# A change to a kernel

A Trainium2 kernel in Tile for eight cores. Each change is traced through the code before it is run; then its result is given, and at the end why.

## The inputs

From the reference program:

~~~python
D_MODEL = 1024
BATCH = 1
SEQ = 1024
DEPTH = 1
HEAD_DIM = 64
ATTN_HEADS = 8
ATTN_KV_HEADS = 2
ATTN_GROUP = ATTN_HEADS // ATTN_KV_HEADS
WINDOW = 128
ATTN_WIDTH = ATTN_HEADS * HEAD_DIM
ATTN_KV_WIDTH = ATTN_KV_HEADS * HEAD_DIM
RET_HEADS = 4
RET_HEAD_DIM = 128
RET_WIDTH = RET_HEADS * RET_HEAD_DIM
RET_CHUNK = 128
PEER_HEADS = 8
PEER_N_KEYS = 128
PEER_N_EXPERTS = PEER_N_KEYS * PEER_N_KEYS
PEER_QUERY_DIM = 256
PEER_HALF_DIM = PEER_QUERY_DIM // 2
PEER_TOPK = 16
PEER_BLOCK = 128
DEEPNORM_ALPHA = (2 * DEPTH) ** 0.25
DEEPNORM_BETA = (8 * DEPTH) ** -0.25
LN_EPS = 1e-5
GN_EPS = 1e-5
IN_SPLITS = (ATTN_WIDTH, ATTN_KV_WIDTH, ATTN_KV_WIDTH, RET_WIDTH, RET_WIDTH, RET_WIDTH, RET_WIDTH, D_MODEL, D_MODEL)
IN_WIDTH = sum(IN_SPLITS)
V_COLUMN_GROUPS = (2, 5)
kernel_name = "hybrid_swa_retention_peer_deepnorm"
_drawn_inputs = setup_float32
def setup_float32(seed: int = 0) -> dict:
    key = jax.random.key(0)
    ks = jax.random.split(key, 16)
    f32 = jnp.float32
    def normal(k, shape, scale):
        return jax.random.normal(k, shape, f32) * scale
    col_scale = np.concatenate([np.full((w,), DEEPNORM_BETA if i in V_COLUMN_GROUPS else 1.0, np.float32)
                                for i, w in enumerate(IN_SPLITS)])
    return {
        "x": normal(ks[0], (BATCH, SEQ, D_MODEL), 1.0),
        "w_in": normal(ks[1], (DEPTH, D_MODEL, IN_WIDTH), D_MODEL ** -0.5) * jnp.asarray(col_scale),
        "attn_sinks": normal(ks[2], (DEPTH, ATTN_HEADS), 0.5),
        "ret_gn_gain": 1.0 + normal(ks[3], (DEPTH, RET_WIDTH), 0.02),
        "w_attn_branch": normal(ks[4], (DEPTH, ATTN_WIDTH, D_MODEL), DEEPNORM_BETA * ATTN_WIDTH ** -0.5),
        "w_ret_branch": normal(ks[5], (DEPTH, RET_WIDTH, D_MODEL), DEEPNORM_BETA * RET_WIDTH ** -0.5),
        "w_out": normal(ks[6], (DEPTH, D_MODEL, D_MODEL), DEEPNORM_BETA * D_MODEL ** -0.5),
        "ln_mix_gain": 1.0 + normal(ks[7], (DEPTH, D_MODEL), 0.02),
        "ln_mix_bias": normal(ks[8], (DEPTH, D_MODEL), 0.02),
        "w_peer_query": normal(ks[9], (DEPTH, D_MODEL, PEER_HEADS * PEER_QUERY_DIM), D_MODEL ** -0.5),
        "peer_sub_keys": normal(ks[10], (DEPTH, 2, PEER_N_KEYS, PEER_HALF_DIM), PEER_HALF_DIM ** -0.5),
        "peer_down": normal(ks[11], (DEPTH, PEER_N_EXPERTS, D_MODEL), D_MODEL ** -0.5),
        "peer_up": normal(ks[12], (DEPTH, PEER_N_EXPERTS, D_MODEL), DEEPNORM_BETA),
        "ln_ffn_gain": 1.0 + normal(ks[13], (DEPTH, D_MODEL), 0.02),
        "ln_ffn_bias": normal(ks[14], (DEPTH, D_MODEL), 0.02),
    }
def setup_float32(seed=0):
    import zlib
    import numpy as np
    out = dict(_drawn_inputs(seed))
    spreads = {}
    factors = {'attn_sinks': 4.683, 'ret_gn_gain': 5.16, 'ln_ffn_gain': 2.741, 'ln_ffn_bias': 2.873}
    for name, (base, spread) in spreads.items():
        noise = np.random.default_rng([zlib.crc32(name.encode()), seed]).standard_normal(out[name].shape)
        drawn = base * np.exp(spread * noise) if base else spread * noise
        out[name] = __import__('jax').numpy.asarray(drawn.astype(out[name].dtype))
    for name, factor in factors.items():
        out[name] = (out[name] * factor).astype(out[name].dtype)
    return out
def setup_inputs():
    return {k: jnp.asarray(v).astype(jnp.bfloat16) for k, v in setup_float32(0).items()}
~~~

## The kernel

This version passes the check below. Parts that the changes do not touch are left out, as marked.

~~~python
import contextlib
import ml_dtypes
import numpy as np
import concourse.bass as bass
import concourse.tile as tile
from concourse import mybir
AF = mybir.ActivationFunctionType
ALU = mybir.AluOpType
AX = mybir.AxisListType
BF = mybir.dt.bfloat16
FH = mybir.dt.float16
F32 = mybir.dt.float32
U32 = mybir.dt.uint32
GRP = [list(range(8))]
ALPHA = 2.0 ** 0.25
EPS = 1e-5
def input_shard_spec():
    return {}
def _tables():
    h = np.arange(4, dtype=np.float64)
    lg = np.log1p(-(2.0 ** (-5.0 - h)))
    pos = np.arange(128, dtype=np.float64)
# ... lines 23 to 46 left out
def kernel(tc, ins, outs):
# ... lines 48 to 61 left out
    NH = 3
    NS = 2
    NC = 8 - NH
    ND = 8 - NS
# ... lines 66 to 69 left out
    V, S, G, T, D = nc.vector, nc.scalar, nc.gpsimd, nc.tensor, nc.sync
    with tc.sbuf_pool(name="c", bufs=1) as gp, \
         tc.tile_pool(name="dr", bufs=1, space=bass.MemoryType.DRAM) as dp, \
         tc.psum_pool(name="pq", bufs=1) as pq, \
         tc.manual_schedule(), contextlib.ExitStack() as es:
        es1 = contextlib.ExitStack()
        cp = es1.enter_context(tc.sbuf_pool(name="p1", bufs=1))
        def ps(dt=F32, shape=(128, 512)):
            return pq.tile(list(shape), dt, name="ps", tag="ps", bufs=7)
        ident = gp.tile([128, 128], BF, name="ident")
        xall = cp.tile([128, 8, 1024], BF, name="xall", tag="w16")
# ... lines 81 to 84 left out
        winA = cp.tile([128, 8, 352], BF, name="winA", tag="winA")
# ... lines 86 to 89 left out
        xp = cp.tile([128, 1024], BF, name="xp", tag="xp")
        D.dma_start(out=xp[:], in_=x_d[0, bass.ds(prev * 128, 128), :])
        wkv = cp.tile([128, 8, 256], BF, name="wkv", tag="wkv")
        D.dma_start(out=wkv[:], in_=win[:, :, 512:768])
        winB = cp.tile([128, 8, 256], BF, name="winB", tag="wB")
        D.dma_start(out=winB[:], in_=win[:, :, bass.ds(pid * 256 + 2816, 256)])
        identh = gp.tile([128, 128], FH, name="identh")
        D.dma_start(out=identh[:], in_=t_idh[:, :])
        tab3 = cp.tile([128, 3, 512], FH, name="tab3")
        D.dma_start(out=tab3[:], in_=t_tab[:, :, :, :].rearrange("p a h t -> p a (h t)"))
        nd = cp.tile([128, 256], BF, name="nd")
        D.dma_start(out=nd[:], in_=t_nd[bass.ds(pid, 1), :, :].rearrange("a p f -> (a p) f"))
        wts = cp.tile([128, 7, 4], FH, name="wts")
        D.dma_start(out=wts[:].rearrange("p m h -> p (m h)"), in_=t_w[bass.ds(pid, 1), :, :].rearrange("a p f -> (a p) f"))
        sink = cp.tile([128, 8], BF, name="sink")
        D.dma_start(out=sink[:], in_=ins["attn_sinks"][0:1, :].to_broadcast([128, 8]))
        gng = cp.tile([128, 512], BF, name="gng")
        D.dma_start(out=gng[:], in_=ins["ret_gn_gain"][0:1, :].to_broadcast([128, 512]))
        xc = cp.tile([128, 1024], BF, name="xc")
        D.dma_start(out=xc[:], in_=x_d[0, bass.ds(pid * 128, 128), :])
        lgr = cp.tile([16, 128], BF, name="lgr")
        D.dma_start(out=lgr[0:8, :], in_=ins["ln_mix_gain"][0].rearrange("(k p) -> k p", p=128))
        D.dma_start(out=lgr[8:16, :], in_=ins["ln_mix_bias"][0].rearrange("(k p) -> k p", p=128))
        sub = cp.tile([128, 2, 128], BF, name="sub")
        D.dma_start(out=sub[:], in_=ins["peer_sub_keys"][0].rearrange("a n d -> n a d"))
        wab = cp.tile([128, 4, 1024], BF, name="wab")
        D.dma_start(out=wab[:], in_=ins["w_attn_branch"][0].rearrange("(k p) n -> p k n", p=128))
        mhalf = gp.tile([128, 8], F32, name="mhalf")
        V.memset(mhalf[:], -0.5)
        hsA = cp.tile([128, 8, 352], FH, name="hsA", tag="hsA")
        hsB = cp.tile([128, 8, 256], FH, name="hsB")
        hA = cp.tile([128, 8, 352], FH, name="hA")
        hB = cp.tile([128, 8, 256], FH, name="hB")
        ckv = cp.tile([128, 512], BF, name="ckv")
        ckva = cp.tile([128, 8, 512], BF, name="ckva", tag="ckva")
        x1T = gp.tile([128, 8, 128], FH, name="x1T")
        x1A = gp.tile([128, 8, 8, 128], FH, name="x1A", tag="x16")
        with tc.collective(replica_groups=GRP, shared_outs=[hA[:], hB[:], ckva[:], x1A[:]], sems=4) as cc:
            xT = gp.tile([128, 8, 1024], BF, name="xT", tag="xT16")
            def tx(b):
                pt = ps(BF, (128, 8, 128))
                for k in range(8):
                    T.transpose(pt[:, k, :], xall[:, b, k * 128:(k + 1) * 128], ident[:])
                V.tensor_copy(xT[:, :, b * 128:(b + 1) * 128], pt[:])
            def mm_pe(b):
                p = ps()
                for k in range(8):
                    T.matmul(p[:, :256], xT[:, k, b * 128:(b + 1) * 128], winB[:, k, :], start=(k == 0), stop=(k == 7))
                return p
            def mm_b(b, eng):
                eng(hsB[:, b, :], mm_pe(b)[:, :256])
# ... lines 141 to 153 left out
            wrb = cp.tile([128, 4, 1024], BF, name="wrb")
# ... lines 155 to 158 left out
            idS = cp.tile([128, 8, 128], BF, name="idS")
            for h in range(8):
                V.tensor_scalar(idS[:, h, :], ident[:], 2.0 ** (-(h + 1)), None, op0=ALU.mult)
            nsk = cp.tile([128, 8], F32, name="nsk")
            V.tensor_scalar(nsk[:], sink[:], -1.0, None, op0=ALU.mult)
            xpT = cp.tile([128, 8, 128], BF, name="xpT")
# ... lines 165 to 169 left out
            kaT = cp.tile([128, 256], FH, name="kaT")
            vp = cp.tile([128, 128], FH, name="vp")
# ... lines 172 to 182 left out
            lgc = cp.tile([128, 16], F32, name="lgc")
            skT = gp.tile([128, 2, 128], BF, name="skT")
# ... lines 185 to 187 left out
            qv = cp.tile([128, 4, 2, 64], FH, name="qv")
            V.tensor_copy(qv[:], fa[:, 0:512].rearrange("p (g m d) -> p m g d", g=2, m=4))
            kdec = cp.tile([128, 512], FH, name="kdec")
            V.tensor_tensor(kdec[:], fa[:, 1280:1792], tab3[:, 1, :], op=ALU.mult)
            vr = fa[:, 1792:2304]
            pt = ps(FH, (128, 8, 128))
            for m in range(4):
                T.transpose(pt[:, m, :], qv[:, m].rearrange("p g d -> p (g d)"), identh[:])
            T.transpose(pt[:, 4, :], fa[:, 512:640], identh[:])
            qaT = cp.tile([128, 4, 128], FH, name="qaT")
            S.mul(qaT[:], pt[:, 0:4, :], 0.125)
            pc = ps()
            for h in range(4):
                T.matmul(pc[:, h * 128:(h + 1) * 128], kdec[:, h * 128:(h + 1) * 128], vr[:, h * 128:(h + 1) * 128], start=True, stop=True)
            V.tensor_copy(ckv[:].rearrange("p (e h) -> p h e", h=4), pc[:].rearrange("p (h e) -> p h e", h=4))
            V.tensor_copy(kaT[:, 128:256], pt[:, 4, :])
# ... lines 204 to 206 left out
            wo = cp.tile([128, 8, 1024], BF, name="wo", tag="w16")
# ... lines 208 to 211 left out
            wqt = [gp.tile([128, 1, 2048], BF, name="wq%d" % q, tag="w4%d" % q) for q in range(4)]
            wqt += [gp.tile([128, 2, 2048], BF, name="wq%d" % q, tag="w8%d" % q) for q in range(2)]
            wq = [t[:, q, :] for t in wqt for q in range(t.shape[1])]
            def load_wq(ks):
                for k in ks:
                    D.dma_start(out=wq[k], in_=ins["w_peer_query"][0, k * 128:(k + 1) * 128, :])
# ... lines 218 to 223 left out
            qrT = cp.tile([128, 4, 128], FH, name="qrT")
            V.tensor_scalar(qrT[:], ptr[:, 0:4, :], 128.0 ** -0.5, None, op0=ALU.mult)
            krT = cp.tile([128, 4, 128], FH, name="krT")
            S.copy(krT[:], ptr[:, 4:8, :])
            fg = cp.tile([128, 512], F32, name="fg")
            G.tensor_tensor(fg[:], fa[:, 2304:2816], gng[:], op=ALU.mult)
            mx = cp.tile([128, 8], F32, name="mx")
            nmx = cp.tile([128, 8], F32, name="nmx")
            pr = cp.tile([128, 8, 256], FH, name="pr", tag="pr")
            sums = cp.tile([128, 8], F32, name="sums")
# ... lines 234 to 255 left out
            esk = cp.tile([128, 8], F32, name="esk")
            V.tensor_tensor(esk[:], nmx[:], nsk[:], op=ALU.subtract)
            S.activation(esk[:], esk[:], AF.Exp)
            tg = cp.tile([128, 512], FH, name="tg")
# ... lines 260 to 263 left out
            qrD = cp.tile([128, 4, 128], FH, name="qrD")
# ... lines 265 to 268 left out
            rP = cp.tile([128, 4, 128], FH, name="rP")
# ... lines 270 to 272 left out
            prT = cp.tile([128, 16, 128], FH, name="prT", tag="winA")
            gsil = cp.tile([128, 512], F32, name="gsil")
            pro = [ps(), ps()]
            def tr_pr(q4):
                p = ps(FH, (128, 8, 128))
                for j in range(8):
                    hd, s = (q4 * 8 + j) // 2, j % 2
                    T.transpose(p[:, j, :], pr[:, hd, s * 128:(s + 1) * 128], identh[:])
                S.copy(prT[:, q4 * 8:(q4 + 1) * 8, :], p[:])
# ... lines 282 to 285 left out
            for h in range(4):
                T.matmul(po(h), rP[:, h, :], vr[:, h * 128:(h + 1) * 128], start=True, stop=False)
                for m in range(7):
                    T.matmul(po(h), qrD[:, h, :], ckv4[:, m, :, h], start=False, stop=(m == 6))
            st = cp.tile([128, 4, 6], F32, name="st")
            mv = cp.tile([128, 4, 2], F32, name="mv")
            rstd = cp.tile([128, 4], F32, name="rstd")
            rn = cp.tile([128, 512], F32, name="rn")
            ret = cp.tile([128, 512], FH, name="ret")
# ... lines 295 to 304 left out
            rsum = cp.tile([128, 8], F32, name="rsum")
# ... lines 306 to 323 left out
            dst0 = cp.tile([128, 4, 1024], BF, name="dst0", tag="ckva")
# ... lines 325 to 327 left out
            lng = cp.tile([128, 1024], BF, name="lng")
            D.dma_start(out=lng[:], in_=ins["ln_mix_gain"][0:1, :].to_broadcast([128, 1024]))
            lnb = cp.tile([128, 1024], BF, name="lnb")
            D.dma_start(out=lnb[:], in_=ins["ln_mix_bias"][0:1, :].to_broadcast([128, 1024]))
            pos = gp.tile([128, 240], U32, name="pos")
            D.dma_start(out=pos[:], in_=t_pos[0:1, :].to_broadcast([128, 240]))
            attn = cp.tile([128, 8, 64], FH, name="attn")
            V.tensor_tensor(attn[:], pav[:].rearrange("p (h d) -> p h d", h=8),
                            rsum[:].unsqueeze(2).to_broadcast([128, 8, 64]), op=ALU.mult)
            aT = cp.tile([128, 8, 128], FH, name="aT")
            af = attn[:].rearrange("p h d -> p (h d)")
            th = cp.tile([128, 2, 1024], FH, name="th", tag="pr")
            tab = cp.tile([128, 2, 1024], FH, name="tab", tag="hsA")
            dwa = gp.tile([128, 8, 8, 128], BF, name="dwa", tag="xT16")
            dwT = [dwa[:, q] for q in range(8)]
            def trans_pe(src, tag="ps"):
                p = pq.tile([128, 8, 128], BF, name=tag, tag=tag, bufs=1 if tag == "sp" else 7)
                for k in range(8):
                    T.transpose(p[:, k, :], src[:, k * 128:(k + 1) * 128], ident[:])
                return p
            def trans(i, src, tag="ps"):
                S.copy(dwT[i], trans_pe(src, tag)[:])
            pa, pb = [ps(), ps()], [ps(), ps()]
            def branch(p, w, c0, hf):
                for c in range(4):
                    T.matmul(p[hf][:], aT[:, c0 + c, :], w[:, c, hf * 512:(hf + 1) * 512], start=(c == 0), stop=(c == 3))
# ... lines 354 to 371 left out
            mg = cp.tile([128, 1024], FH, name="mg")
            mgT = cp.tile([128, 8, 128], FH, name="mgT")
# ... lines 374 to 393 left out
            z1 = cp.tile([128, 1024], F32, name="z1", tag="wB")
            s6 = cp.tile([128, 4, 6], F32, name="s6")
# ... lines 396 to 399 left out
            m2 = cp.tile([128, 2], F32, name="m2")
            V.bn_aggr(m2[:], s6[:])
            r1 = cp.tile([128, 1], F32, name="r1")
            V.tensor_scalar(r1[:], m2[:, 1:2], EPS, None, op0=ALU.add)
            G.tensor_tensor(r1[:], r1[:], mhalf[:, 0:1], op=ALU.pow)
            nb = cp.tile([128, 1], F32, name="nb")
            V.scalar_tensor_tensor(nb[:], m2[:, 0:1], -1.0, r1[:], op0=ALU.mult, op1=ALU.mult)
            x1n = cp.tile([128, 1024], FH, name="x1n")
# ... lines 408 to 420 left out
        x1h = gp.tile([128, 1024], FH, name="x1h")
        G.tensor_tensor(x1h[:], x1n[:], lng[:], op=ALU.mult)
        G.tensor_tensor(x1h[:], x1h[:], lnb[:], op=ALU.add)
        blk = gp.tile([128, 128], F32, name="blk")
        gb2 = gp.tile([128, 2, 128], BF, name="gb2")
        sel = gp.tile([128, 24], FH, name="sel")
        x1p = gp.tile([128, 8, 128], FH, name="x1p")
        pk3 = gp.tile([128, 3, 8, 16], FH, name="pk3")
        pT = gp.tile([128, 3, 128], FH, name="pT")
        x1d = dp.tile([128, 1024], FH, name="x1d")
        qT = cp.tile([128, 16, 128], FH, name="qT", tag="wkv")
        hs_ = gp.tile([128, 16, 128], F32, name="hs_", tag="hs")
        def query(h):
            p = ps()
            for j in range(2):
                for k in range(8):
                    T.matmul(p[:, j * 128:(j + 1) * 128], wq[k][:, (h * 2 + j) * 128:(h * 2 + j + 1) * 128], x1T[:, k, :],
                             start=(k == 0), stop=(k == 7))
            S.copy(qT[:, h * 2:h * 2 + 2, :], p[:, 0:256].rearrange("p (a t) -> p a t", a=2))
        def score(h):
            p = ps()
            for j in range(2):
                T.matmul(p[:, j * 128:(j + 1) * 128], qT[:, h * 2 + j, :], skT[:, j, :], start=True, stop=True)
            V.scalar_tensor_tensor(hs_[:, h * 2:h * 2 + 2, :].bitcast(U32), p[:, 0:256].rearrange("p (a t) -> p a t", a=2).bitcast(U32),
                                   0xFFFFFF80, pos[:, 0:128].unsqueeze(1).to_broadcast([128, 2, 128]),
                                   op0=ALU.bitwise_and, op1=ALU.bitwise_or)
        hv = gp.tile([128, 16, 16], F32, name="hv")
        def top16(rows, vals):
            for r, v in zip(rows, vals):
                V.max(v[:, 0:8], r)
            for r, v in zip(rows, vals):
                V.match_replace(r, v[:, 0:8], r, -3e38)
            for r, v in zip(rows, vals):
                V.max(v[:, 8:16], r)
        def top_half(h):
            top16([hs_[:, h * 2 + u, :] for u in range(2)], [hv[:, h * 2 + u, :] for u in range(2)])
# ... lines 457 to 474 left out
        dwT += [t[:, q] for t in [gp.tile([128, 2, 8, 128], BF, name="dwT%d" % q, tag="w4%d" % q) for q in range(4)] for q in range(2)]
        es1.close()
        p2 = es.enter_context(tc.sbuf_pool(name="p2", bufs=1, reuse_waits="tile"))
        io = p2.tile([128, 128, 16], FH, name="io")
        act = p2.tile([128, 16, NC, 128], FH, name="act")
        uw = p2.tile([128, 16, 1024], BF, name="uw")
        grv = [p2.tile([128, 8, 256], FH, name="grv%d" % c) for c in range(ND)]
        yrv = [p2.tile([128, 8, 128], BF, name="yrv%d" % c, tag="yrv", bufs=ND) for c in range(ND)]
        orb = p2.tile([128, 8, 256], BF, name="orb")
        orw = [orb[(c - ND) * 64:(c - ND + 1) * 64] for c in range(ND, 8)]
        orv = [t[0:64].bitcast(BF) for t in grv] + orw
        es3 = contextlib.ExitStack()
        p3 = es3.enter_context(tc.sbuf_pool(name="p3", bufs=1, reuse_waits="tile"))
        dst = []
        def load_down(q):
            t = p3.tile([128, 2, 1024], BF, name="dst%d" % q, tag="dst", bufs=3)
            D.dma_start(out=t[:], in_=dsrc[:, bass.ds(pid * 16 + 4 + q * 2, 2), :])
            dst.append(t)
        for q in range(3):
            load_down(q)
        def down(i, mid=None):
            for hf in range(2):
                if hf and mid:
                    mid()
                p = ps()
                for k in range(8):
                    T.matmul(p[:, 0:64 * NC], dwT[i][:, k, :], x1A[:, hf * 4:(hf + 1) * 4, k, 0:16 * NC],
                             start=(k == 0), stop=(k == 7))
                S.activation(act[:, i].rearrange("p c (r t) -> p r c t", r=8)[:, hf * 4:hf * 4 + 4],
                             p[:, 0:64 * NC].rearrange("p (r c t) -> p r c t", r=4, c=NC), AF.Gelu)
        hi = p3.tile([128, 16, 16], U32, name="hi")
        cand = p3.tile([128, 8, 112], F32, name="cand")
# ... lines 507 to 523 left out
        eiA = p2.tile([128, NH, 16], U32, name="eiA")
        gcA = p2.tile([128, NH, 16], F32, name="gcA")
        eiF = p3.tile([128, NH, 16], F32, name="eiF")
        pick = p3.tile([128, 2, NH, 8, 16], FH, name="pick")
# ... lines 528 to 531 left out
        def own_head(o, p, cs):
            n = cs.stop - cs.start
            t = p3.tile([128, NH, 8, 16], F32, name="own", tag="own")
            V.tensor_tensor(t[:, cs], p[:, cs.start * 128:cs.stop * 128].rearrange("p (c h k) -> p c h k", c=n, h=8),
                            sel[:, 0:8].unsqueeze(1).unsqueeze(3).to_broadcast([128, n, 8, 16]), op=ALU.mult)
            r = o if o is gcA else eiF
            V.tensor_reduce(r[:, cs], t[:, cs].rearrange("p c h k -> p c k h"), axis=AX.X, op=ALU.add)
            if r is eiF:
                V.tensor_copy(o[:, cs], r[:, cs])
        def pick_index():
            p = ps()
            for c in range(NH):
                for a in range(2):
                    T.matmul(p[:, c * 128:(c + 1) * 128], pick[:, 1 - a, c].rearrange("p h t -> p (h t)"), hk(a),
                             start=(a == 0), stop=(a == 1))
            own_head(eiA, p, slice(0, 1))
            own_head(eiA, p, slice(1, NH))
        def pick_gate():
            p = ps()
            for c in range(NH):
                T.matmul(p[:, c * 128:(c + 1) * 128], pick[:, 0, c].rearrange("p h t -> p (h t)"), hk(2), start=True, stop=True)
            own_head(gcA, p, slice(0, NH))
        def step(i, mid=None):
            if i < 6:
                trans(4 + 2 * i, dst[i][:, 0, :])
                trans(5 + 2 * i, dst[i][:, 1, :])
                if i + 3 < 6:
                    load_down(i + 3)
            down(i, mid)
        tv = p3.tile([128, 8, 16], F32, name="tv")
        for h in range(0, 8, 2):
            top16([cand[:, h + u, :] for u in range(2)], [tv[:, h + u, :] for u in range(2)])
        gt = p3.tile([128, 8, 16], F32, name="gt")
        step(0)
        hie = gp.tile([128, 16, 16, 16], FH, name="hie", tag="hs")
# ... lines 567 to 571 left out
        def load_up(b4):
            D.dma_start(out=uw[:, b4 * 4:(b4 + 1) * 4, :], in_=usrc[:, b4 * 4:(b4 + 1) * 4, :])
        for b4 in range(4):
            load_up(b4)
        ab = p3.tile([128, 2, 128], U32, name="ab")
        tif = tv[:].rearrange("p h k -> p (h k)").bitcast(U32)
        V.tensor_scalar(ab[:, 0, :], tif, 4, 15, op0=ALU.logical_shift_right, op1=ALU.bitwise_and)
        V.tensor_scalar(ab[:, 1, :], tif, 15, None, op0=ALU.bitwise_and)
        abh = p3.tile([128, 2, 8, 16], FH, name="abh")
        V.tensor_copy(abh[:].rearrange("p a h k -> p a (h k)"), ab[:])
        oh = gp.tile([128, 16, 16, 16], FH, name="oh", tag="w80")
        abk = abh[:].rearrange("p a h k -> p (a h) k")
        for rs in (slice(0, 4), slice(4, 16)):
            V.tensor_tensor(oh[:, rs], abk[:, rs].unsqueeze(2).to_broadcast([128, rs.stop - rs.start, 16, 16]),
                            io[:, 0:16, :].unsqueeze(1).to_broadcast([128, rs.stop - rs.start, 16, 16]), op=ALU.is_equal)
        V.tensor_tensor(gt[:], tv[:], tv[:, :, 0:1].to_broadcast([128, 8, 16]), op=ALU.subtract)
        step(3)
        S.activation(gt[:], gt[:], AF.Tanh, scale=0.5)
        G.tensor_tensor(oh[:, 0:4], oh[:, 0:4], hie[:, 0:4], op=ALU.mult)
        V.tensor_tensor(oh[:, 4:16], oh[:, 4:16], hie[:, 4:16], op=ALU.mult)
        for w in (8, 4, 2):
            V.tensor_tensor(oh[:, :, 0:w, :], oh[:, :, 0:w, :], oh[:, :, w:2 * w, :], op=ALU.add)
        V.tensor_tensor(pk3[:, 0:2].rearrange("p a h k -> p (a h) k"), oh[:, :, 0, :], oh[:, :, 1, :], op=ALU.add)
        step(4)
        step(5, pick_index)
        gbuf = {}
        ring = []
        def gather(c, k, up_row):
            t = ring.pop(0)
            G.indirect_dma_start(out=t, out_offset=None, in_=ins["peer_up" if up_row else "peer_down"][0],
                                 in_offset=bass.IndirectOffsetOnAxis(ap=eiA[:, c - NC, k:k + 1], axis=0))
            if up_row:
                rows.append((c, k, t, slot[0]))
            else:
                gbuf[c, k] = t
        rows = []
        def more(tag, n=4):
            t = gp.tile([128, n, 1024], BF, name="gring_" + tag, tag=tag)
            ring.extend(t[:, q, :] for q in range(n))
        todo = [(c, k) for c in range(NC, 8) for k in range(16)]
        gq = [(c, k, False) for c, k in todo] + [(c, k, True) for c in range(ND, 8) for k in range(16)]
        slot = [-1]
        def feed(n):
            for _ in range(n):
                if gq and ring:
                    gather(*gq.pop(0))
        more("hs")
        feed(4)
        gq_ = p3.tile([128, 8, 16], F32, name="gq_")
        V.tensor_scalar(gq_[:], gt[:], -1.0, 1.0, op0=ALU.mult, op1=ALU.add)
        V.reciprocal(gq_[:], gq_[:])
        V.scalar_tensor_tensor(gt[:], gt[:], 1.0, gq_[:], op0=ALU.add, op1=ALU.mult)
        gs = p3.tile([128, 8], F32, name="gs")
        V.tensor_reduce(gs[:], gt[:], axis=AX.X, op=ALU.add)
        V.reciprocal(gs[:], gs[:])
        V.tensor_tensor(gt[:], gt[:], gs[:].unsqueeze(2).to_broadcast([128, 8, 16]), op=ALU.mult)
        V.tensor_copy(pk3[:, 2], gt[:])
        step(6)
        step(7)
        pick_gate()
        pt = ps(FH, (128, 8, 128))
        for a in range(3):
            T.transpose(pt[:, a, :], pk3[:, a].rearrange("p h k -> p (h k)"), identh[:])
        V.tensor_copy(pT[:], pt[:, 0:3, :])
        es3.close()
        p4 = es.enter_context(tc.sbuf_pool(name="p4", bufs=1, reuse_waits="tile"))
        with tc.collective(replica_groups=GRP, shared_outs=[t[:] for t in grv + yrv + [orb]], sems=24) as cc:
            xr, gc, acc = {}, {}, {}
            for c in range(NC, 8):
                gc[c] = gcA[:, c - NC, :]
                cs = slice(c * 16, (c + 1) * 16)
                xr[c] = p4.tile([128, 1024], FH, name="xr%d" % c, tag="xr", bufs=2)
                D.dma_start(out=xr[c][:], in_=x1d[cs, :].unsqueeze(0).to_broadcast([8, 16, 1024]))
                acc[c] = p4.tile([128, 16], F32, name="acc%d" % c)
                V.memset(acc[c][:], 0.0)
            wd, spb, last = {}, {}, {}
            zrow = p4.tile([1, 128], FH, name="zrow")
            V.memset(zrow[:], 0.0)
            def spread(c):
                V.tensor_tensor(gl[c][:], gl[c][:], gc[c], op=ALU.mult)
                wd[c] = p4.tile([128, 16, 16], FH, name="wd%d" % c)
                V.tensor_tensor(wd[c][:], gl[c][:].unsqueeze(2).to_broadcast([128, 16, 16]),
                                sel[:, 8:24].unsqueeze(1).to_broadcast([128, 16, 16]), op=ALU.mult)
            def sparse_up(c, k, t):
                if k == 0:
                    spb[c] = pq.tile([128, 512], F32, name="sp", tag="sp", bufs=1)
                    T.matmul(spb[c][:, 0:128], identh[0:1, :], zrow[:], start=True, stop=False)
                for j in range(8):
                    T.matmul(spb[c][:, j * 16:(j + 1) * 16], t[:, j * 128:(j + 1) * 128], wd[c][:, k, :],
                             start=False, stop=(k == 15 and j == 7))
                ring.append(t)
                if k == 15:
                    ysb[c] = p4.tile([128, 128], FH, name="ysb", tag="ysb", bufs=1)
                    S.copy(ysb[c][:].rearrange("p (t j) -> p j t", j=8), spb.pop(c)[:, 0:128].rearrange("p (j t) -> p j t", j=8))
                    fs[c] = slot[0] + 1
            ysb, fs = {}, {c: 2 * c + 2 + (c < 3 or c == 5) for c in range(ND)}
            HOLD = 10
            def sparse(lag):
                n = 0
                while rows and n < 6 and len(rows) + len(gq) > HOLD and rows[0][3] <= slot[0] - lag and rows[0][0] in wd and done[rows[0][0]] + 2 <= slot[0]:
                    c, k, t, _ = rows.pop(0)
                    sparse_up(c, k, t)
                    n += 1
            def dot(c, k):
                t = gbuf.pop((c, k))
                ring.append(t)
                pd = p4.tile([128, 1024], FH, name="pd", tag="pd", bufs=3)
                if k % 8 == 7:
                    V.scalar_tensor_tensor(pd[:], t, 1.0, xr[c][:], op0=ALU.mult, op1=ALU.mult, accum_out=acc[c][:, k:k + 1])
                else:
                    V.tensor_tensor(pd[:], t, xr[c][:], op=ALU.mult)
                    S.activation(pd[:], pd[:], AF.Copy, accum_out=acc[c][:, k:k + 1])
            gl, Ls, pw = {}, {}, {}
            def weigh_gelu(c):
                gl[c] = p4.tile([128, 16], F32, name="gl", tag="gl", bufs=2)
                S.activation(gl[c][:], acc[c][:], AF.Gelu)
            def weigh_mask(c):
                V.tensor_tensor(gl[c][:], gl[c][:], gc[c], op=ALU.mult)
                Ls[c] = p4.tile([128, 8, 16], FH, name="L", tag="L", bufs=2)
                V.tensor_tensor(Ls[c][:], gl[c][:].unsqueeze(1).to_broadcast([128, 8, 16]),
                                sel[:, 0:8].unsqueeze(2).to_broadcast([128, 8, 16]), op=ALU.mult)
            def weigh_mm(c):
                pw[c] = ps()
                T.matmul(pw[c][:, 0:16], Ls.pop(c)[:].rearrange("p h k -> p (h k)"), sel[:, 8:24], start=True, stop=True)
            def weigh_put(c):
                V.tensor_copy(pT[:, 2, c * 16:(c + 1) * 16], pw.pop(c)[:, 0:16])
            AB = {}
            At = gp.tile([128, 2, 128, 16], FH, name="At", tag="w80")
            Bt = gp.tile([128, 2, 128, 16], FH, name="Bt", tag="w81")
            def onehot(c):
                A, B = At[:, c % 2], Bt[:, c % 2]
                ts_ = slice(c * 16, (c + 1) * 16)
                bc = lambda a: pT[:, a, ts_].unsqueeze(1).to_broadcast([128, 128, 16])
                V.tensor_tensor(A, io[:], bc(0), op=ALU.is_equal)
                V.tensor_tensor(A, A, bc(2), op=ALU.mult)
                V.tensor_tensor(B, io[:], bc(1), op=ALU.is_equal)
                AB[c] = (A, B)
            def gates(c):
                A, B = AB.pop(c)
                gs_ = p4.tile([128, 8, 16, 16], FH, name="gs_", tag="gs_", bufs=2)
                gv = gs_[:].rearrange("p r i t -> p (r i) t")
                for t4 in range(4):
                    p = ps()
                    for j in range(4):
                        t = t4 * 4 + j
                        T.matmul(p[:, j * 128:(j + 1) * 128], B[:, :, t], A[:, :, t], start=True, stop=True)
                    if c < NC:
                        S.copy(gv[:, :, t4 * 4:(t4 + 1) * 4], p[:].rearrange("p (t i) -> p i t", t=4))
                    else:
                        S.copy(gs_[:, :, t4 * 4:(t4 + 1) * 4, :], p[:].rearrange("p (t r i) -> p r t i", t=4, r=8))
                cc.remote_dma_broadcast_einops(grv[c][:], gs_[:].rearrange("p r i t -> p r (i t)"),
                                               remote_sem=cc.sems[c], rearrange="R p S x -> S p R x")
                cc.wait_inc(cc.sems[c], 16, acquire=[grv[c][:]])
            def mult(c, i0=0, i1=16):
                a = act[:, i0:i1, c, :].rearrange("p i (r t) -> p i r t", r=8)
                g = grv[c][:].rearrange("p r (i t) -> p i r t", i=16)[:, i0:i1]
                V.tensor_tensor(a, a, g, op=ALU.mult)
            ups = {}
            def fin_all(qs):
                for q in qs:
                    fin_mean(q)
                for q in qs:
                    fin_norm(q)
                    if slot[0] < 10 or q >= ND:
                        late.append(q)
                    else:
                        fin_out(q)
            def up(c, dh, mid):
                if dh == 0:
                    ups[c] = p4.tile([128, 1024], BF, name="part", tag="part", bufs=2)
                part = ups[c]
                n = 256 if c == ND - 1 and dh else 512
                w = lambda i: act[:, i, c, :] if c < NC else grv[c][:].rearrange("p r (t i) -> p (r t) i", i=16)[:, :, i]
                for d0 in range(dh * 512, dh * 512 + 512, n):
                    p = ps()
                    for i in range(16):
                        if i == 6 and c == 5 and n == 512 or i == 12 and d0 == 512 and n == 256:
                            fin_all(mid)
                        T.matmul(p[:, 0:n], w(i), uw[:, i, d0:d0 + n], start=(i == 0), stop=(i == 15))
                    (S.copy if dh == 0 or d0 > 512 else V.tensor_copy)(part[:, d0:d0 + n], p[:, 0:n])
                if dh:
                    cc.remote_dma_broadcast_einops(yrv[c][:], part[:], remote_sem=cc.sems[8 + c],
                                                   rearrange="R (S t) (c f) -> S (t c) R f", sizes=dict(c=8))
                    cc.wait_inc(cc.sems[8 + c], 16, acquire=[yrv[c][:]])
                if c < 5:
                    fin_all(mid)
            fin, late = {}, []
            def fin_sum(c):
                if c >= ND:
                    p = ps()
                    fin[c] = {"p": p[:, 0:64].bitcast(FH), "b": p}
                    T.transpose(fin[c]["p"], ysb[c][:], identh[:])
                    return
                if c in (2, 3, 4):
                    fin[c] = {}
                    return
                p = ps()
                fin[c] = {"p": p[:, 0:128], "b": p}
                for r in range(8):
                    T.matmul(p[:, 0:128], ident[:], yrv[c][:, r, :], start=(r == 0), stop=(r == 7))
            def fin_z(c):
                f = fin[c]
                f["z"] = p4.tile([128, 128], F32, name="z", tag="z", bufs=3)
                sq = p4.tile([128, 128], F32, name="sq", tag="sq", bufs=1)
                f["ss"] = p4.tile([128, 2], F32, name="ss", tag="ss", bufs=3)
                if "p" not in f:
                    f["p"] = f["z"][:]
                    V.tensor_reduce(f["p"], yrv[c][:].rearrange("p r f -> p f r"), axis=AX.X, op=ALU.add)
                V.scalar_tensor_tensor(f["z"][:], x1p[:, c, :], ALPHA, f["p"], op0=ALU.mult, op1=ALU.add,
                                       accum_out=f["ss"][:, 0:1])
                V.scalar_tensor_tensor(sq[:], f["z"][:], 1.0, f["z"][:], op0=ALU.mult, op1=ALU.mult, accum_out=f["ss"][:, 1:2])
            def fin_mean(c):
                fin[c]["pm"] = (fin[c].get("b") or ps())[:, 128:130]
                T.matmul(fin[c]["pm"], blk[:], fin[c]["ss"][:], start=True, stop=True)
            def fin_norm(c):
                f = fin[c]
                z, pm = f["z"], f["pm"]
                vr = f["vr"] = p4.tile([128, 1], F32, name="vr_", tag="vr_", bufs=3)
                V.tensor_scalar(vr[:], pm[:, 0:1], pm[:, 0:1], -EPS, op0=ALU.mult, op1=ALU.add)
                V.scalar_tensor_tensor(vr[:], pm[:, 1:2], 1.0, vr[:], op0=ALU.mult, op1=ALU.subtract)
                G.tensor_tensor(vr[:], vr[:], mhalf[:, 0:1], op=ALU.pow)
                V.scalar_tensor_tensor(z[:], z[:], pm[:, 0:1], gb2[:, 0, :], op0=ALU.subtract, op1=ALU.mult)
            def fin_out(c):
                f = fin.pop(c)
                z, vr = f["z"], f["vr"]
                ob = p4.tile([128, 128], BF, name="ob", tag="ob", bufs=2)
                V.scalar_tensor_tensor(ob[:], z[:], vr[:], gb2[:, 1, :], op0=ALU.mult, op1=ALU.add)
                cc.remote_dma_broadcast_einops(orv[c], ob[:], remote_sem=cc.sems[16 + c], repeat="R (q c) f -> S q R (c f)", sizes=dict(c=2))
                cc.wait_inc(cc.sems[16 + c], 16, acquire=[orv[c]])
                D.dma_start(out=out[0].flatten().rearrange("(r c q f) -> c q r f", r=8, c=8, q=64)[c], in_=orv[c])
            done = {}
            def dots(n):
                for _ in range(n):
                    if todo and todo[0] in gbuf:
                        c, k = todo.pop(0)
                        dot(c, k)
                        if k == 15:
                            done[c] = slot[0]
            onehot(0)
            more("xT16", 8)
            feed(8)
            step(8)
            step(9)
            more("w40", 2)
            feed(2)
            dots(2)
            gates(0)
            step(10)
            dots(2)
            feed(4)
            onehot(1)
            step(11)
            more("w41", 2)
            feed(2)
            dots(2)
            feed(2)
            step(12)
            dots(2)
            feed(2)
            gates(1)
            onehot(2)
            step(13)
            more("w42", 2)
            feed(2)
            dots(2)
            feed(2)
            step(14)
            mult(0, 0, 13)
            dots(2)
            feed(2)
            onehot(3)
            gates(2)
            step(15)
            more("w43", 2)
            more("x16", 8)
            feed(8)
            mult(0, 13, 16)
            mult(1)
            dots(2)
            feed(4)
            for k in done:
                weigh_gelu(k)
            for s_ in range(12):
                slot[0] = s_
                c, dh = s_ // 2, s_ % 2
                for q in sorted(fs):
                    if s_ == fs[q] + 1:
                        fin_z(q)
                mid = [q for q in sorted(fs) if s_ == fs[q] + 1 + (q < 3)]
                if not dh and 1 <= c < NC - 1:
                    mult(c + 1)
                for k in done:
                    if k < ND and s_ == done[k] + 3:
                        weigh_put(k)
                dots(2)
                if s_ == 10:
                    spread(7)
                while late:
                    fin_out(late.pop(0))
                if s_ == 1:
                    onehot(4)
                for k in list(done):
                    if k >= ND:
                        if s_ == done[k] + 1 and s_ < 10:
                            spread(k)
                        continue
                    if s_ == done[k] + 1:
                        weigh_mask(k)
                    if s_ == max(done[k], 0) + 6:
                        onehot(k)
                dots(1)
                if s_ == 11:
                    sparse(2)
                up(c, dh, mid)
                dots(1 - s_ % 2)
                feed(5 if s_ < 4 else 4 if s_ < 6 else 7)
                if s_ < 11:
                    sparse(3)
                if s_ in (0, 3):
                    gates(3 + s_ // 3)
                for k in list(done):
                    if s_ == done[k]:
                        weigh_gelu(k)
                    elif k < ND and s_ == done[k] + 2:
                        weigh_mm(k)
                    elif k < ND and s_ == max(done[k], 0) + 7:
                        gates(k)
                for q in sorted(fs, reverse=True):
                    if s_ == fs[q]:
                        fin_sum(q)
            def rest(n):
                for _ in range(n):
                    sparse_up(*rows.pop(0)[:3])
            feed(len(gq))
            while late:
                fin_out(late.pop(0))
            assert rows and rows[0][0] == 7
            assert done[7] == 9
            rest(len(rows))
            fin_sum(7)
            fin_sum(5)
            fin_z(7)
            fin_z(5)
            fin_mean(7)
            fin_mean(5)
            fin_norm(7)
            fin_norm(5)
            fin_out(7)
            fin_out(5)
~~~

## The check

Each version is built for the chip and then run in the instruction-level simulator with its race detector on. The run must end, and the outputs must be finite and agree with the reference within bounds. A version can fail by a data race, a semaphore race, a deadlock, NaN or inf, wrong values, a read of memory that it has not written, or a refusal by the build. The simulator fills memory that was never written with NaN and refuses most reads of bytes that still belong to an earlier tile. Tile gives a tile its slot at its first write; tiles of one tag take their slots in the order in which the code first writes them, while other ready work may be reordered; a deadlock over slots is found when the kernel is built. The race detector takes semaphore waits and drains, with what follows from them, as order. Queue order serves between TensorE's matmuls and transposes, except in the row-tile case below; on another engine it does not order a compute instruction's write after an earlier compute instruction's read, whatever the distance. It also counts as data races, when nothing orders them, two engines on one PSUM bank and 32-partition quadrant, reads included; two matmuls from different row tiles of one tiling mode into one bank and quadrant; and two Pool instructions in which different Q7 cores both read or both write the same 16 partitions, the cores being counted from each operand's start partition. A wait on an engine's compute instruction covers its earlier compute instructions. Most reads of SBUF or PSUM bytes last written under another tensor's name are refused, padding included.

## Change 1, to the kernel above

~~~diff
--- before.py
+++ after.py
@@ -866,7 +866,7 @@
                 dots(2)
                 if s_ == 10:
                     spread(7)
-                while late:
+                while late and s_ != 10:
                     fin_out(late.pop(0))
                 if s_ == 1:
                     onehot(4)
~~~

### Trace

1. The single hunk changes the drain of `late` inside `for s_ in range(12)`: `while late:` becomes `while late and s_ != 10:`. It touches the list `late`, and through `fin_out` the tiles `ob` (tag "ob", bufs=2), `z` (tag "z", bufs=3), `vr_` (tag "vr_", bufs=3), `ss`, the sends to `orv[c]` and `cc.sems[16 + c]`, and the output DMA.

2. Which entries are in `late` at s_=10? `fs = {c: 2*c + 2 + (c < 3 or c == 5)}` for c in 0..5 gives 0:3, 1:5, 2:7, 3:8, 4:10, 5:13. For c=6, `sparse_up` sets `fs[c] = slot[0] + 1` at k=15. `fin_z(q)` runs at fs+1: 0 at 4, 1 at 6, 2 at 8, 3 at 9, 4 at 11. `mid` holds q at fs+1+(q<3): 0 at 5, 1 at 7, 2 at 9, 3 at 9, 4 at 11. Thus at s_=9, mid=[2,3], plus possibly 6.

3. When is `fin_all(mid)` called at s_=9? There c=4, dh=1, so `if c < 5: fin_all(mid)` runs after `up`. In `fin_all`, `slot[0] < 10` is true, so 2 and 3 go to `late`. At s_=10 the old code drained both before `up(5, 0, ...)`. The new code leaves them until s_=11. The final `while late` after the loop remains, so nothing is lost.

4. What happens at s_=11, in order? First `for q in sorted(fs): if s_ == fs[q] + 1: fin_z(q)`, which precedes the drain. Since fs[4]+1 = 11, `fin_z(4)` runs, and it allocates `f["z"]` from tag "z" with bufs=3. Live z tiles then: 2 and 3 (their readers, `fin_out`, are not yet issued). Is a third live one present, namely 6?

5. When is fs[6] set? Rows for c=6 come from `gq`: 48 peer_down gathers, (5..7), then 32 peer_up (6,k),(7,k). Down rows number 48; done[7]==9 is asserted. `sparse` requires `done[6]+2 <= slot[0]`.
Dots before the loop: after step 9, 10, 11, 12, 13, 14 and 15, two each, giving 14. Per slot: 2+1 plus 1 on even slots, so 4,3,4,3,... Cumulative: s0 18, s1 21, s2 25, s3 28, s4 32, s5 35, s6 39, s7 42, s8 46, s9 49. Hence k=15 of c=5 is the 16th, slot 0; c=6 the 32nd, slot 4; c=7 the 48th, slot 9. The last agrees with the assertion.

6. Feeds: ring 4+8+2+2+2+2+8=28 tiles. Pre-loop feeds issue as many as the ring allows: 4, 8, 2, then 4 (capped by two returned dots), and so on; total issued is at most 28+14=42. In s0: 4 dots, feed 5 → at most 46; s1: 3 dots → 49, first up row. Then s2 feed 5 but ring gains 4: about 53; s3 56; s4 60 (feed 4); s5 63 (feed 4); s6 up to 67 and sparse returns after that. The 16th up row is number 64, issued about slot 6.

7. With lag 3, row slot ≤ slot-3, and done[6]+2=6. At s6 rows from slots 1..3 are eligible (about 8); six are taken. HOLD: len(rows)+len(gq) > 10 of 32 left holds. At s7, slots ≤4: six more, bounded by 12 issued by slot 4 (60-48). At s8, slots ≤5: 15 available, so three more. At s9, slots ≤6: row 16 completes (k=15), if not delayed. Remaining is 16 or so > 10, so HOLD permits. So fs[6] = 10, with `fin_sum(6)` at s10 and `fin_z(6)` at s11. The pre-loop cap leaves it possible for one slot of shift, but the rows issued per slot cannot move it before 9.

8. Therefore at s_=11 `sorted(fs)` gives `fin_z(4)` then `fin_z(6)`. The z order is 0,1,2,3,4,6. With three slots, z(4) takes the slot of z(1), free after `fin_out(1)` at s8. z(6) needs the slot of z(2), whose last reader is `fin_out(2)`, which now follows `fin_z(6)` in program order at s11.

9. Does the order cycle? `fin_z(6)` on VectorE writes z(6), waiting for release of z(2); the release depends on `V.scalar_tensor_tensor(ob...z...)` of `fin_out(2)`, later on the same VectorE queue under `tc.manual_schedule()`. The writer stands ahead of the reader it waits for. Tags "ss" and "vr_" do not rescue it. In the original, 2 and 3 were drained at s10, before both.

10. Could 6 fall to fs=11 instead? Then `fin_z(6)` would require s_=12, never run in the loop, and the epilogue names only 7 and 5; the passing code would lose 6. So fs[6] ≤ 10. If fs[6] were 9, `fin_z(6)` would run at s10, filling three z's (2,3,6), and `fin_z(4)` at s11 would again need z(2). Either way the cycle stands. Only fs[6]≤8 would escape, and step 7 excludes it.

11. The forecast: a wait over the "z" slots that cannot be met, caught when the kernel is built. No race or wrong value precedes it; data and sends are otherwise unchanged.

Verdict before the run: it deadlocks (chance of passing: 6 in 100).

### Result

The version deadlocked.

~~~text
concourse.bass_interp.DeadlockException: Deadlock detected!
Tile z_2722 (needed by I-2725, InstTensorScalarPtr from kernel.py::780) is waiting for a slot of tag 'z' (without tag= or offset=, a tile's tag is its name) of pool 'p4' (bufs=3); all of that tag's slots are held by z_2551, z_2635, z_2716.
If the tiles on a line above must be live at the same time, raise bufs= for their tag or give some of them another tag.
Core 0, ins I-2726, InstTensorScalarPtr from kernel.py::782 deadlocked waiting for instruction I-2725, InstTensorScalarPtr from kernel.py::780 to complete in instruction I-2726
Core 0, ins I-2728, InstTensorScalarPtr from kernel.py::798 deadlocked waiting for instruction I-2726, InstTensorScalarPtr from kernel.py::782 to start in instruction I-2728
Core 0, ins I-2729, InstRemoteDMABroadcastHostgenTriggerAnt from kernel.py::799 deadlocked waiting for instruction I-2728, InstTensorScalarPtr from kernel.py::798 to complete in instruction I-2729
Core 0, ins I-2730, InstRemoteWaitInc from kernel.py::800 deadlocked waiting for instruction I-2729, InstRemoteDMABroadcastHostgenTriggerAnt from kernel.py::799 to complete in instruction I-2730
Core 0, ins I-2731, InstDMACopy from kernel.py::801 deadlocked waiting for instruction I-2730, InstRemoteWaitInc from kernel.py::800 to complete in instruction I-2731
Core 0, ins I-2733, InstTensorScalarPtr from kernel.py::798 deadlocked waiting for instruction I-2728, InstTensorScalarPtr from kernel.py::798 to start in instruction I-2733
Core 0, ins I-2734, InstRemoteDMABroadcastHostgenTriggerAnt from kernel.py::799 deadlocked waiting for instruction I-2733, InstTensorScalarPtr from kernel.py::798 to complete in instruction I-2734
Core 0, ins I-2734, InstRemoteDMABroadcastHostgenTriggerAnt from kernel.py::799 deadlocked waiting for instruction I-2730, InstRemoteWaitInc from kernel.py::800 to start in instruction I-2734
[cut]
~~~

## Trying a fix

Steps 8 and 9 found it. z_2722 is z(6), first written by I-2725 at line 780; z_2551, z_2635 and z_2716 are z(2), z(3) and z(4). I-2728 at line 798 is the postponed `fin_out(2)`. The repair must put that drain before slot 11's `fin_z` calls.

~~~diff
--- before.py
+++ after.py
@@ -855,4 +855,6 @@
                 slot[0] = s_
                 c, dh = s_ // 2, s_ % 2
+                while late and s_ == 11:
+                    fin_out(late.pop(0))
                 for q in sorted(fs):
                     if s_ == fs[q] + 1:
~~~

Blocks 2 and 3 still skip slot 10, but their last reads of z now precede z(4) and z(6), so three slots suffice. No tile or byte is added. The tags vr_ and ob keep their use order, and slot 10 sends nothing else, so the sends keep theirs. Later z(7) and z(5) find z freed by the same drain. The remaining risk is scheduling around left-out lines. Chance of passing: 93 in 100.

The patched version passed the check.

The run confirms that draining ahead of slot 11's `fin_z` calls builds and computes rightly; the patched version was not run on a chip. It cures the fault. The drain still skips slot 10; given up is only that `fin_z(4)` and `fin_z(6)` precede it. "z(7) and z(5) find z freed by the same drain" is false for z(5). Its slot is one that z(4) or z(6) held, freed by `fin_out(4)` inside slot 11's `fin_all` or by `fin_out(6)` in the drain after the loop. "The repair must put that drain before slot 11's `fin_z` calls" is too strict: before `fin_z(6)` would do, since z(4) had a slot.

## Why change 1 failed

A tile gets its slot at its first write, so the last read of the tile that held the slot must not be held up behind that write. Here `fin_out(2)` stands behind the first write of z(6) in VectorE's queue. With `bufs=3`, the fourth live tile of the tag has nowhere to go. The rule comes from the stated check, which finds a slot deadlock when the kernel is built. In the passing kernel the drain at s_=10 freed z(2) and z(3) before `fin_z(4)` and `fin_z(6)`.

On a chip. The build stops while the instructions are being ordered, so no program exists and nothing reaches a chip.

The trace in hindsight. Steps 7 to 9 decided it. Recounted: 42 gathers issued before the loop, then 46, 49, 53, 56, 60, 63, 67; row 64 goes out at slot 6, c=6 completes at s_=9, so fs[6] = 10.

Step 7's "leaves it possible for one slot of shift" is false: the printed loops fix the counts, and the shift is none.

Step 10's "Only fs[6]≤8 would escape" is false. With 8, 6 joins `late` at s_=9, so 2, 3 and 6 fill the slots and `fin_z(4)` sticks. Only 7 or less escapes.

Two slips did not matter. Step 1 lists `ss` among the tiles that `fin_out` touches, but `fin_out` does not touch `ss`. Step 6's "4 (capped by two returned dots)" is false: `dots(2)` runs twice before that `feed(4)`, so four tiles had returned.

The first result settles the doubt over fs[6]: the stuck first write is a TensorScalarPtr, and z(4) is first written by `tensor_reduce`, so the stuck tile is not z(4), as it would be with 8 or 9. The patched version's pass fits this: once 2 and 3 are drained, z(4) and z(6) find slots among three.

To carry over. When a change postpones the call that last reads a pooled tile, list every tile of that tag first written before the new position in the code's order, and compare the live count with `bufs`.
